# MLA latent stage: V evacuation moved to ScalarE, query rope double-buffered with its sine product on GpSimd, and adaLN matmuls of the V stage issued one step later

A Trainium2 kernel in raw Bass, reviewed for correctness before it was run.

## The reference

~~~python
import math
import jax, jax.numpy as jnp
from jax import lax
import numpy as np
D_MODEL = 1024
BATCH = 1
SEQ = 512
DEPTH = 2
N_MIXERS = 2
N_FOX = (DEPTH + 1) // 2
N_MLA = DEPTH // 2
FOX_HEADS = 16
FOX_HEAD_DIM = D_MODEL // FOX_HEADS
MLA_HEADS = 16
MLA_NOPE_DIM = D_MODEL // MLA_HEADS
MLA_ROPE_DIM = MLA_NOPE_DIM // 2
MLA_V_DIM = D_MODEL // MLA_HEADS
MLA_Q_RANK = D_MODEL // 4
MLA_KV_RANK = D_MODEL // 8
D_FF = 4 * D_MODEL
Q_BLOCK = 128
ROPE_THETA = 10000.0
NORM_EPS = 1e-6
N_MOD = 6
kernel_name = "hybrid_fox_mla_adaln_trunk"
def rms_norm(x, g):
    x32 = x.astype(jnp.float32)
    y = x32 * lax.rsqrt(jnp.mean(x32 * x32, axis=-1, keepdims=True) + NORM_EPS)
    return y.astype(x.dtype) * g
def causal_block_attention(logits_fn, v):
    S = v.shape[1]
    outs = []
    for qb in range(S // Q_BLOCK):
        q0, q1 = qb * Q_BLOCK, (qb + 1) * Q_BLOCK
        logits = logits_fn(q0, q1)
        allowed = jnp.arange(q1)[None, :] <= jnp.arange(q0, q1)[:, None]
        logits = jnp.where(allowed, logits, -jnp.inf)
        p = jax.nn.softmax(logits, axis=-1).astype(v.dtype)
        outs.append(jnp.einsum('bhqk,bkhd->bqhd', p, v[:, :q1]))
    return jnp.concatenate(outs, axis=1)
def rope_cos_sin(positions, dim):
    inv_freq = ROPE_THETA ** (-jnp.arange(0, dim, 2, dtype=jnp.float32) / dim)
    ang = positions.astype(jnp.float32)[..., None] * inv_freq
    return jnp.cos(ang), jnp.sin(ang)
def apply_rope(x, cos, sin):
    half = x.shape[-1] // 2
    x1, x2 = x[..., :half], x[..., half:]
    cos = cos.astype(x.dtype)
    sin = sin.astype(x.dtype)
    return jnp.concatenate([x1 * cos - x2 * sin, x2 * cos + x1 * sin], axis=-1)
def fox_mixer(h, w_in, b_f, w_out):
    B, S, _ = h.shape
    proj = h @ w_in
    q = proj[..., :D_MODEL].reshape(B, S, FOX_HEADS, FOX_HEAD_DIM)
    k = proj[..., D_MODEL:2 * D_MODEL].reshape(B, S, FOX_HEADS, FOX_HEAD_DIM)
    v = proj[..., 2 * D_MODEL:3 * D_MODEL].reshape(B, S, FOX_HEADS, FOX_HEAD_DIM)
    log_f = jax.nn.log_sigmoid((proj[..., 3 * D_MODEL:] + b_f).astype(jnp.float32))
    F = jnp.cumsum(log_f, axis=1).transpose(0, 2, 1)
    scale = FOX_HEAD_DIM ** -0.5
    def logits_fn(q0, q1):
        s = jnp.einsum('bqhd,bkhd->bhqk', q[:, q0:q1], k[:, :q1],
                       preferred_element_type=jnp.float32)
        return s * scale + (F[:, :, q0:q1, None] - F[:, :, None, :q1])
    o = causal_block_attention(logits_fn, v)
    return o.reshape(B, S, D_MODEL) @ w_out
def mla_mixer(h, cos, sin, w_dq, q_norm_g, w_uq, w_dkv, kv_norm_g, w_ukv, w_out):
    B, S, _ = h.shape
    cq = rms_norm(h @ w_dq, q_norm_g)
    q = (cq @ w_uq).reshape(B, S, MLA_HEADS, MLA_NOPE_DIM + MLA_ROPE_DIM)
    q_nope = q[..., :MLA_NOPE_DIM]
    q_rope = apply_rope(q[..., MLA_NOPE_DIM:], cos[:, :, None, :], sin[:, :, None, :])
    dkv = h @ w_dkv
    ckv = rms_norm(dkv[..., :MLA_KV_RANK], kv_norm_g)
    k_rope = apply_rope(dkv[..., MLA_KV_RANK:], cos, sin)
    kv = (ckv @ w_ukv).reshape(B, S, MLA_HEADS, MLA_NOPE_DIM + MLA_V_DIM)
    k_nope = kv[..., :MLA_NOPE_DIM]
    v = kv[..., MLA_NOPE_DIM:]
    scale = (MLA_NOPE_DIM + MLA_ROPE_DIM) ** -0.5
    def logits_fn(q0, q1):
        s = jnp.einsum('bqhd,bkhd->bhqk', q_nope[:, q0:q1], k_nope[:, :q1],
                       preferred_element_type=jnp.float32)
        s = s + jnp.einsum('bqhd,bkd->bhqk', q_rope[:, q0:q1], k_rope[:, :q1],
                           preferred_element_type=jnp.float32)
        return s * scale
    o = causal_block_attention(logits_fn, v)
    return o.reshape(B, S, MLA_HEADS * MLA_V_DIM) @ w_out
def sq_relu_mlp(h, w1, w2):
    a = jax.nn.relu(h @ w1)
    return (a * a) @ w2
def setup_inputs(seed: int = 0) -> dict:
    key = jax.random.key(seed)
    ks = iter(jax.random.split(key, 32))
    D = D_MODEL
    def nrm(shape, fan_in, mult=1.0):
        return jax.random.normal(next(ks), shape, jnp.float32) * (mult * fan_in ** -0.5)
    def gain(shape):
        return 1.0 + 0.02 * jax.random.normal(next(ks), shape, jnp.float32)
    x = jax.random.normal(next(ks), (BATCH, SEQ, D), jnp.float32)
    c = jax.random.normal(next(ks), (BATCH, D), jnp.float32)
    offs = jax.random.randint(next(ks), (BATCH, 1), 0, 4096, dtype=jnp.int32)
    positions = (jnp.arange(SEQ, dtype=jnp.int32)[None, :] + offs).astype(jnp.int32)
    return {
        "x": x,
        "c": c,
        "positions": positions,
        "ada_w": nrm((DEPTH, D, N_MOD * D), D),
        "ada_b": 0.02 * jax.random.normal(next(ks), (DEPTH, N_MOD * D), jnp.float32),
        "norm_mix_g": gain((DEPTH, D)),
        "norm_mlp_g": gain((DEPTH, D)),
        "fox_w_in": nrm((N_FOX, D, 3 * D + FOX_HEADS), D),
        "fox_b_f": jax.random.uniform(next(ks), (N_FOX, FOX_HEADS), jnp.float32, 2.0, 6.0),
        "fox_w_out": nrm((N_FOX, D, D), D),
        "mla_w_dq": nrm((N_MLA, D, MLA_Q_RANK), D),
        "mla_q_norm_g": gain((N_MLA, MLA_Q_RANK)),
        "mla_w_uq": nrm((N_MLA, MLA_Q_RANK, MLA_HEADS * (MLA_NOPE_DIM + MLA_ROPE_DIM)), MLA_Q_RANK),
        "mla_w_dkv": nrm((N_MLA, D, MLA_KV_RANK + MLA_ROPE_DIM), D),
        "mla_kv_norm_g": gain((N_MLA, MLA_KV_RANK)),
        "mla_w_ukv": nrm((N_MLA, MLA_KV_RANK, MLA_HEADS * (MLA_NOPE_DIM + MLA_V_DIM)), MLA_KV_RANK),
        "mla_w_out": nrm((N_MLA, MLA_HEADS * MLA_V_DIM, D), MLA_HEADS * MLA_V_DIM),
        "mlp_w1": nrm((DEPTH, D, D_FF), D),
        "mlp_w2": nrm((DEPTH, D_FF, D), D_FF),
        "final_norm_g": gain((D,)),
    }
def reference(x, c, positions, ada_w, ada_b, norm_mix_g, norm_mlp_g,
              fox_w_in, fox_b_f, fox_w_out,
              mla_w_dq, mla_q_norm_g, mla_w_uq, mla_w_dkv, mla_kv_norm_g, mla_w_ukv, mla_w_out,
              mlp_w1, mlp_w2, final_norm_g):
    cos, sin = rope_cos_sin(positions, MLA_ROPE_DIM)
    c_act = jax.nn.silu(c)
    for i in range(DEPTH):
        mod = (c_act @ ada_w[i] + ada_b[i])[:, None, :]
        sh_m, sc_m, g_m, sh_f, sc_f, g_f = jnp.split(mod, N_MOD, axis=-1)
        h = rms_norm(x, norm_mix_g[i]) * (1 + sc_m) + sh_m
        j = i // N_MIXERS
        if i % N_MIXERS == 0:
            y = fox_mixer(h, fox_w_in[j], fox_b_f[j], fox_w_out[j])
        else:
            y = mla_mixer(h, cos, sin, mla_w_dq[j], mla_q_norm_g[j], mla_w_uq[j],
                          mla_w_dkv[j], mla_kv_norm_g[j], mla_w_ukv[j], mla_w_out[j])
        x = x + g_m * y
        h = rms_norm(x, norm_mlp_g[i]) * (1 + sc_f) + sh_f
        x = x + g_f * sq_relu_mlp(h, mlp_w1[i], mlp_w2[i])
    return rms_norm(x, final_norm_g)
_drawn_inputs = setup_inputs
def setup_inputs(seed=0):
    import zlib
    import numpy as np
    out = dict(_drawn_inputs(seed))
    spreads = {}
    factors = {'norm_mix_g': 5.379,
     'norm_mlp_g': 2.74,
     'mla_q_norm_g': 8.0,
     'mla_kv_norm_g': 8.0,
     'final_norm_g': 2.887}
    for name, (base, spread) in spreads.items():
        noise = np.random.default_rng([zlib.crc32(name.encode()), seed]).standard_normal(out[name].shape)
        drawn = base * np.exp(spread * noise) if base else spread * noise
        out[name] = __import__('jax').numpy.asarray(drawn.astype(out[name].dtype))
    for name, factor in factors.items():
        out[name] = (out[name] * factor).astype(out[name].dtype)
    return out
~~~

## The kernel before

This version passed the check below.

Parts that the change does not touch are left out, as marked.

~~~python
import math
from contextlib import ExitStack
import concourse.bass as bass
from concourse import mybir
F32 = mybir.dt.float32
F32R = mybir.dt.float32r
BF16 = mybir.dt.bfloat16
I32 = mybir.dt.int32
ALU = mybir.AluOpType
ACT = mybir.ActivationFunctionType
AXX = mybir.AxisListType.X
P = 128
T = 512
D = 1024
C = D // P
TB = T // P
HEADS = 16
HD = D // HEADS
ROPE = HD // 2
PAIRS = HEADS // 2
QR, KVR = D // 4, D // 8
DFF = 4 * D
GROUPS = DFF // (C * P)
UW = 256
UNIT = C * UW
HALF = UNIT // 2
ADA_UNITS = 2 * 6 * D // UW
ADA_START = 8
EPS = 1e-6
NEG = -1e30
INV_2PI = 1 / (2 * math.pi)
ROUND = 1.5 * 2.0 ** 23
TWO_PI_PARTS = (6.28125, 0.0019340515136718750, 1.2556659146e-06)
FOX_SCALE = HD ** -0.5
MLA_SCALE = (HD + ROPE) ** -0.5
MLA_K = HD + ROPE
F_AT = 96
PTS = 384
PTH = PTS * 3 + T
U_V = 0
U_QK = U_V + 4
U_FOUT = U_QK + PAIRS
U_MLP = (U_FOUT + 4, U_FOUT + 4 + 32 + 4 + PAIRS + 4)
U_DKV = U_MLP[0] + 32
U_DQ, U_MV, U_QROPE = U_DKV + 1, U_DKV + 2, U_DKV + 3
U_MQK = U_DKV + 4
U_MOUT = U_MQK + PAIRS
N_UNITS = U_MLP[1] + 32
MQK_W = 3 * P
D_V = 0
D_FOUT = 16
D_MLP = (D_FOUT + C, D_FOUT + C + 64 + 4 + 8 + 4 + C)
D_DKV = D_MLP[0] + 64
D_DQ, D_MV, D_QROPE = D_DKV + 2, D_DKV + 4, D_DKV + 12
D_MOUT = D_DKV + 16
RING = 4
TD_FOUT = 16
TD_MLP = (TD_FOUT + C, TD_FOUT + C + 32 + 16 + C)
TD_DKV = TD_MLP[0] + 32
TD_MOUT = TD_DKV + 16
ADA_ORDER = [(layer, w) for layer in range(2) for w in ("sc_m", "sh_m", "g_m", "sh_f", "sc_f", "g_f")]
ADA_EARLY = 16
ADA_GP = (1, 4, 8, 10, 12, 14)
ADA_STEPS = (8, 7)
ADA_SLOT = (0, 1, 2, 3, 4, 5, 6, 0, 3, 4, 5, 6, 0, 3, 4, 5)
ADA_PE = (2, 6)
ADA_MM = (0, 2, 1, 3, 6, 4, 5, 7, *range(8, ADA_EARLY))
# ... lines 68 to 76 left out
CV_C = 0
CV_ADAB = CV_C + C
CV_GMIX = CV_ADAB + 2 * ADA_UNITS
CV_GMLP = CV_GMIX + 2 * C
CV_GFIN = CV_GMLP + 2 * C
CV_GQ = CV_GFIN + C
CV_GKV = CV_GQ + 2
CV_BF = CV_GKV + 1
CV_N = CV_BF + 1
CC_ID = 0
CC_MASK = CC_ID + P
CC_FREQ = CC_MASK + P
CC_EPS = CC_FREQ + 1
CC_SIGN = CC_EPS + 1
CC_N = CC_SIGN + 1
def trunk(nc, xt, pos, cvec, cconst, ada, w_v, w_qk, w_f, w_fout, w_dkv, w_dq, w_mv, w_qrope, w_mqk, w_mout, w_mlp, f_dram, yt):
    ctx = ExitStack()
    with ctx:
        def sb(name, shape, dt):
            return ctx.enter_context(nc.sbuf_tensor(name, shape, dt))
        def sem(name):
            return ctx.enter_context(nc.semaphore(name))
# ... lines 99 to 118 left out
        mod = sb("mod", [P, 2 * ADA_UNITS], F32)
        acol = sb("acol", [P, C], F32)
        adaacc = sb("adaacc", [P, 4, UW], F32)
        warm = sb("warm", [P, 1], F32)
        nmax, rsum, rinv = sb("nmax", [P, 2, 2], F32), sb("rsum", [P, 2, 2], F32), sb("rinv", [P, 2, 2], F32)
        f_rows = [kb[part][F_AT:F_AT + HEADS, :] for part in range(2)]
        wf_raw = sb("wf_raw", [P, C * HEADS], F32)
        wf_hi, wf_lo = (t[:, 0:C * HEADS].rearrange("p (c h) -> p c h", c=C) for t in (pt_hi, pt_lo))
        ps = [ctx.enter_context(nc.psum_tensor(f"ps{i}", [P, T], F32)) for i in range(8)]
        S_BANK = [[ps[0], ps[1]], [ps[2], ps[3]]]
        T_BANK = [ps[4], ps[5]]
        PQ, PK = ps[6], ps[7]
        ident = cc[:, CC_ID:CC_ID + P]
        sc = v_raw
        prob = [[pe_[:, 2 * r + s, :] for s in range(2)] for r in range(2)]
        cos_t, sin_t = adab[:, 0, :], adab[:, 1, :]
        ada_slots = [t.rearrange("p a t -> p (a t)") for t in (
            adab[:, :, :], v_raw[:, 0:4, :], pe_[:, :, :],
            *(ada_space[:, n:n + 1, :] for n in range(4)))]
        v_tok = v_raw[:, :, :].rearrange("p a t -> p (a t)").rearrange("p (b n) -> p b n", b=TB)
        def mcols(layer, what):
            at = C * ADA_ORDER.index((layer, what))
            return mod[:, at:at + C]
        s_cin, s_xin, s_posin, s_fin = sem("const_in"), sem("x_in"), sem("pos_in"), sem("wf_in")
        s_ast = [sem(f"ada_start_in{i}") for i in range(7)]
        s_ain = [sem(f"ada_in{i}") for i in range(2)]
        s_win = [sem(f"w_in{i}") for i in range(2)]
        s_whi, s_wlo = sem("w_hi_done"), sem("w_lo_done")
        s_astep = [sem("ada_step_vector"), sem("ada_step_gpsimd")]
        s_adamm, s_mod, s_warm = sem("ada_mm"), sem("mod_done"), sem("table_warm")
        s_ones, s_bf, s_csil, s_cact = sem("ones_set"), sem("bf_consts"), sem("silu_act"), sem("silu_dve")
        s_tile = sem("tile_done")
        s_tact, s_tdve = sem("tile_read_act"), sem("tile_read_dve")
        s_xup, s_sq, s_acc = sem("x_updated"), sem("square_done"), sem("square_summed")
        s_ss, s_ln, s_rstd = sem("sumsq_mm"), sem("ln_done"), sem("rstd_done")
        s_acol, s_tm, s_hhi, s_hlo = sem("acol_done"), sem("xhat_done"), sem("h_hi_done"), sem("h_lo_done")
        s_relu, s_sqr, s_ahi, s_alo = sem("relu_done"), sem("relu_squared"), sem("a_hi_done"), sem("a_lo_done")
        s_wf, s_fmm, s_fa, s_fd, s_fr = sem("wf_split"), sem("f_mm"), sem("f_act"), sem("f_dve"), sem("f_rows")
        s_score, s_max, s_exp, s_rinv, s_norm = sem("scores"), sem("rowmax"), sem("exp"), sem("rinv"), sem("normed")
        s_tr, s_pthi, s_ptlo = sem("transposed"), sem("pt_hi_done"), sem("pt_lo_done")
        s_pq, s_pk, s_qhi, s_qlo, s_khi, s_klo = (sem(n) for n in ("q_mm", "k_mm", "q_hi_done", "q_lo_done", "k_hi_done", "k_lo_done"))
        s_qx, s_kx, s_fx = ([sem(f"{n}{s}") for s in range(2)] for n in ("q_rows_in", "k_rows_in", "f_rows_in"))
        s_vhi, s_vlo, s_pv, s_ohi, s_olo = sem("v_hi_done"), sem("v_lo_done"), sem("pv_mm"), sem("o_hi_done"), sem("o_lo_done")
        s_rope, s_rpa, s_kr, s_lat = sem("rope_dve"), sem("rope_act"), sem("krope_rows"), sem("latent_raw")
        s_trig, s_triga, s_qrd, s_qra = sem("trig_dve"), sem("trig_act"), sem("qrope_dve"), sem("qrope_act")
        s_out = [sem(f"y_out{i}") for i in range(C)]
        s_fdram = sem("f_stored")
        s_zero, s_passed = sem("zero_rows"), sem("pool_waits_passed")
        s_yn = sem("y_done")
        block = ctx.enter_context(nc.Block())
        def pt(s, buf, i, n):
            at = s * PTH + P * i
            return buf[:, at:at + PTS * n].rearrange("p (j c) -> p j c", c=PTS)[:, :, 0:P]
        def after(i, r):
            return (i, 1) if r == 0 else (i + 1, 0)
        @block.sync
        def _(sp):
            def load_w(u, src, n=UNIT, narrow=False):
                for hf in range(2):
                    split = 2 * u if narrow else 2 * u + hf - 1
# ... lines 179 to 286 left out
        def _(pool):
# ... lines 288 to 297 left out
            def ada_sum(a, idx, par, buf, arrived):
# ... lines 299 to 303 left out
                for hf in range(2):
# ... lines 305 to 307 left out
                    c = cact[:, hf * C // 2:(hf + 1) * C // 2].unsqueeze(2).to_broadcast([P, C // 2, UW])
                    nc.gpsimd.tensor_tensor(wk, wk, c, ALU.mult).then_inc(s_astep[1], 1)
                    waits((s_astep[1], step + 1))
                    nc.gpsimd.tensor_tensor(w[:, 0:HALF // 2], w[:, 0:HALF // 2], w[:, HALF // 2:HALF], ALU.add).then_inc(s_astep[1], 1)
                    waits((s_astep[1], step + 2))
                    out = w[:, 0:UW] if hf else acc
                    nc.gpsimd.tensor_tensor(out, w[:, 0:UW], w[:, UW:2 * UW], ALU.add).then_inc(s_astep[1], 1)
                    step = step + 3
                waits((s_astep[1], step))
                nc.gpsimd.tensor_tensor(acc, acc, w[:, 0:UW], ALU.add).then_inc(s_astep[1], 1)
            def pair_rows(layer, i, r, more, u, n):
                gp = PAIRS * layer + 2 * i + r
                def norm(st):
                    for s in range(2):
# ... lines 322 to 329 left out
                        waits((s_rinv, 4 * gp + st + 1), before)
                        nc.gpsimd.tensor_scalar(pr, pr, rinv[:, st % 2, s:s + 1], 1.0, ALU.mult, ALU.mult).then_inc(s_norm, 1)
                waits((s_vhi, gp + 1), (s_norm, 8 * gp) if layer == 0 else (s_wlo, 2 * u))
                nc.gpsimd.tensor_tensor(vs_lo[:], v_tok[:, :, bass.ds(P * (2 * i + r), P)], vs_hi[:].bitcast(F32), ALU.subtract).then_inc(s_vlo, 1)
                if layer == 0:
                    norm(0)
                    norm(1)
                if more:
                    slot = r
                    for hf in range(2):
                        a, b = hf * (n // 2), (hf + 1) * (n // 2)
                        waits((s_whi, 2 * u + hf + 1), (s_wlo, 2 * u + 1) if hf else (s_norm, 8 * gp + 4) if layer == 0 else (s_vlo, gp + 1))
                        nc.gpsimd.tensor_tensor(w_lo[:, slot, a:b], w_raw[:, a:b], w_hi[:, slot, a:b].bitcast(F32), ALU.subtract).then_inc(s_wlo, 1)
                if layer == 0:
                    norm(2)
                    norm(3)
            pool.wait_ge(s_zero, 2)
            pool.wait_ge(s_cact, 3)
            for a in ADA_GP:
                idx, slot = ada_own(a)[1], ADA_SLOT[a]
                uses = 16 * sum(ADA_SLOT[b] == slot for b in range(a + 1))
                ada_sum(a, idx, idx % 2, ada_slots[slot], lambda hf: (s_ast[slot], uses))
            for layer, u0, n, then in ((0, U_QK, UNIT, U_FOUT), (1, U_MQK, MQK_W, U_MOUT)):
                waits((s_astep[1], 7 * (6 + 24 * layer)))
                with pool.Fori(0, 3) as i:
                    for r in range(2):
                        pair_rows(layer, i, r, True, u0 + 2 * i + r + 2, n)
                pair_rows(layer, 3, 0, True, then, UNIT)
                pair_rows(layer, 3, 1, False, then + 1, None)
                if layer == 0:
                    waits((s_norm, 8 * PAIRS))
                    with pool.Fori(0, GROUPS) as g:
                        for k in range(6):
                            a = 24 + 6 * g + k
                            ada_sum(a, 6 + 6 * g + k, k % 2, ada_slots[0], lambda hf: (s_ain[hf], 16 * (a - ADA_EARLY + 1)))
        @block.scalar
        def _(act):
            def split_hi(u, n=UNIT, used=None):
                if used is not None:
                    act.wait_ge(*used)
                for hf in range(2):
                    a, b = hf * (n // 2), (hf + 1) * (n // 2)
                    act.wait_ge(s_win[hf], 16 * u + 16)
                    nc.scalar.activation(w_hi[:, slot_of[0], a:b], w_raw[:, a:b], ACT.Copy).then_inc(s_whi, 1)
                slot_of[0] ^= 1
            slot_of = [0]
            def rstd(out, width, k):
# ... lines 377 to 379 left out
                act.wait_ge(s_ss, k + 1)
                nc.scalar.activation(out, T_BANK[1][:], ACT.Ln, bias=cc[:, CC_EPS:CC_EPS + 1], scale=1.0 / width).then_inc(s_ln, 1)
                act.wait_ge(s_ln, k + 1)
                nc.scalar.activation(out, out, ACT.Exp, scale=-0.5).then_inc(s_rstd, 1)
            def squares(n, c):
                if c >= 2:
                    act.wait_ge(s_acc, 6 * n + max(1, c - 2))
                nc.scalar.activation(sc[:, 4 + c % 2, :], x[:, c, :], ACT.Square).then_inc(s_sq, 1)
            def h_chunks(n, layer, what):
                sh = mcols(layer, what)
                for c in range(C):
                    act.wait_ge(s_tm, C * n + c + 1)
                    nc.scalar.activation(h_hi[:, c, :], sc[:, 4 + c % 2, :], ACT.Identity, bias=sh[:, c:c + 1]).then_inc(s_hhi, 1)
            act.wait_ge(s_cin, 32)
            act.wait_ge(s_ones, 1)
            nc.scalar.activation(ctmp[:, 0, :], cv[:, CV_C:CV_C + C], ACT.Exp, scale=-1.0).then_inc(s_csil, 1)
            nc.scalar.activation(id_b[:], ident, ACT.Copy).then_inc(s_bf, 1)
            nc.scalar.activation(mask_b[:], cc[:, CC_MASK:CC_MASK + P], ACT.Copy).then_inc(s_bf, 1)
            act.wait_ge(s_xin, 16)
            for c in range(C):
                squares(0, c)
            act.wait_ge(s_fin, 16)
            nc.scalar.activation(wf_hi[:, :, :].rearrange("p c h -> p (c h)"), wf_raw[:], ACT.Copy).then_inc(s_wf, 1)
            split_hi(0)
            rstd(sc[:, 7, :], D, 0)
# ... lines 405 to 505 left out
            def out_proj(layer, u0, d, td):
                n = 2 * layer + 1
                for k in range(4):
                    split_hi(u0 + k + 1, used=(s_tile, d + 2 * k) if k else (s_pk, PAIRS * (layer + 1)))
                    for c in (2 * k, 2 * k + 1):
                        act.wait_ge(s_tdve, td + c + 1)
                        squares(n, c)
                rstd(sc[:, 7, :], D, n + 2 * (n > 2))
                h_chunks(n, layer, "sh_f")
            def mlp_group(layer, g, last, after_u):
                base = 32 * layer + 8 * g
                for k in range(8):
# ... lines 518 to 522 left out
                    if layer == 0 and last and k == 7:
                        act.wait_ge(s_trig, 8)
                        nc.scalar.activation(sin_t, adab[:, 2, :], ACT.Sin).then_inc(s_triga, 1)
                        act.wait_ge(s_trig, 12)
                        nc.scalar.activation(cos_t, adab[:, 3, :], ACT.Sin).then_inc(s_triga, 1)
                    for j in (2 * k, 2 * k + 1):
                        if k < 4:
                            act.wait_ge(s_tile, D_MLP[layer] + 16 * g + j + 1)
                            nc.scalar.activation(sc[:, j % 2, :], ps[j % RING][:], ACT.Relu).then_inc(s_tact, 1)
                            act.wait_ge(s_sqr, base + j + 1)
                            nc.scalar.activation(o_hi[:, j, :], sc[:, 2 + j % 2, :], ACT.Copy).then_inc(s_ahi, 1)
                        elif last:
                            c = j - 8
                            act.wait_ge(s_tdve, TD_MLP[layer] + 8 * g + c + 1)
                            squares(2 * layer + 2, c)
            def mlp(layer, after_u):
# ... lines 539 to 547 left out
            ckv_raw, cq_raw, cq_n = prob[0][0], (prob[0][1], prob[1][0]), (prob[0][0], prob[1][1])
            act.wait_ge(s_tdve, TD_DKV + 1)
            nc.scalar.activation(sc[:, 4, :], ckv_raw, ACT.Square).then_inc(s_rpa, 1)
            act.wait_ge(s_kr, 3)
            nc.scalar.activation(qa[0][0:ROPE, :], sc[0:ROPE, 1, :], ACT.Copy).then_inc(s_rpa, 1)
            rstd(sc[:, 6, :], KVR, 3)
            split_hi(U_MV, D, used=(s_tile, D_DQ))
            act.wait_ge(s_rope, 1)
            nc.scalar.activation(o_hi[:, 7, :], sc[:, 5, :], ACT.Copy).then_inc(s_rpa, 1)
            act.wait_ge(s_kr, 4)
            for s in range(2):
                nc.scalar.activation(ka[s][HD:MLA_K, :], qa[0][0:ROPE, :].bitcast(F32), ACT.Copy).then_inc(s_rpa, 1)
                nc.scalar.activation(kb[s][HD:MLA_K, :], qa[1][0:ROPE, :].bitcast(F32), ACT.Copy).then_inc(s_rpa, 1)
            for k in range(2):
                act.wait_ge(s_tdve, TD_DKV + 3 + k)
                nc.scalar.activation(adab[:, 2 + k, :], cq_raw[k], ACT.Square).then_inc(s_rpa, 1)
            rstd(adab[:, 3, :], QR, 4)
            for k in range(2):
                act.wait_ge(s_rope, 4 + k)
                nc.scalar.activation(h_hi[:, k, :], cq_n[k], ACT.Copy).then_inc(s_rpa, 1)
            split_hi(U_QROPE, 2 * T, used=(s_tile, D_MV))
            split_hi(U_MQK, MQK_W, used=(s_tile, D_QROPE))
            for k in range(TB):
                act.wait_ge(s_qra, 3 * k + 3)
                nc.scalar.activation(h_hi[:, 2 + k, :], adab[:, 2, :], ACT.Copy, scale=MLA_SCALE).then_inc(s_rpa, 1)
            latent_layer()
            out_proj(1, U_MOUT, D_MOUT, TD_MOUT)
            mlp(1, None)
            rstd(prob[0][0], D, 6)
        @block.vector
        def _(dve):
            slot_of = [0]
            def split_lo(u, n=UNIT):
                for hf in range(2):
                    a, b = hf * (n // 2), (hf + 1) * (n // 2)
                    dve.wait_ge(s_whi, 2 * u + hf + 1)
                    nc.vector.tensor_tensor(w_lo[:, slot_of[0], a:b], w_raw[:, a:b], w_hi[:, slot_of[0], a:b].bitcast(F32),
                                            ALU.subtract).then_inc(s_wlo, 1)
                slot_of[0] ^= 1
            def ada_sum(a, idx, par, k0=0, k1=C):
# ... lines 588 to 592 left out
                for k in range(k0, k1):
                    if early and k == 0:
                        dve.wait_ge(s_ast[slot], 16 * sum(ADA_SLOT[b] == slot for b in range(a + 1)))
                    elif not early and k % 4 == 0:
                        dve.wait_ge(s_ain[k // 4], 16 * (a - ADA_EARLY + 1))
                    w = ada_slots[slot][:, k * UW:(k + 1) * UW]
                    acc = adaacc[:, par, :]
                    if k == 0:
                        nc.vector.tensor_scalar(acc, w, cact[:, 0:1], None, ALU.mult).then_inc(s_astep[0], 1)
                    else:
                        dve.wait_ge(s_astep[0], 8 * idx + k)
                        nc.vector.scalar_tensor_tensor(out=acc, in0=w, scalar=cact[:, k:k + 1], in1=acc,
                                                       op0=ALU.mult, op1=ALU.add).then_inc(s_astep[0], 1)
            def ada_early(a):
                idx = ada_own(a)[1]
                ada_sum(a, idx, idx % 2)
            def ada_add(a, n=1, bank=ps[7]):
                dve.wait_ge(s_adamm, a + n)
                nc.vector.tensor_tensor(mod[:, bass.ds(2 * a, 2 * n)], bank[:, 0:2 * n], cv[:, bass.ds(CV_ADAB + 2 * a, 2 * n)],
                                        ALU.add).then_inc(s_mod, n)
            def sum_square(n, c):
                if c in (0, C - 1):
# ... lines 615 to 618 left out
                a = sc[:, 4, :] if c == 1 else sc[:, 6, :]
                nc.vector.tensor_tensor(sc[:, 6, :], a, sc[:, 4 + c % 2, :], ALU.add).then_inc(s_acc, 1)
            def gain_col(n, gain, layer, what, mods):
                dve.wait_ge(s_mod, mods)
                nc.vector.scalar_tensor_tensor(out=acol[:], in0=mcols(layer, what), scalar=1.0, in1=cv[:, gain:gain + C],
                                               op0=ALU.add, op1=ALU.mult).then_inc(s_acol, 1)
            def h_chunks(n, layer, what, rk):
                sh = mcols(layer, what)
                def lo(c):
                    dve.wait_ge(s_hhi, C * n + c + 1)
                    nc.vector.scalar_tensor_tensor(out=h_lo[:, c, :], in0=sc[:, 4 + c % 2, :], scalar=sh[:, c:c + 1],
                                                   in1=h_hi[:, c, :].bitcast(F32), op0=ALU.add, op1=ALU.subtract).then_inc(s_hlo, 1)
                dve.wait_ge(s_rstd, rk + 1)
                dve.wait_ge(s_acol, n + 1)
                for c in range(C):
                    if c >= 2:
                        dve.wait_ge(s_hlo, C * n + c - 1)
                    nc.vector.scalar_tensor_tensor(out=sc[:, 4 + c % 2, :], in0=x[:, c, :], scalar=acol[:, c:c + 1], in1=sc[:, 7, :],
                                                   op0=ALU.mult, op1=ALU.mult).then_inc(s_tm, 1)
                    if c >= 1:
                        lo(c - 1)
                lo(C - 1)
            dve.wait_ge(s_csil, 1)
            nc.vector.tensor_scalar(ctmp[:, 1, :], ctmp[:, 0, :], 1.0, None, ALU.add).then_inc(s_cact, 1)
            dve.wait_ge(s_cact, 1)
            nc.vector.reciprocal(ctmp[:, 2, :], ctmp[:, 1, :]).then_inc(s_cact, 1)
            dve.wait_ge(s_cact, 2)
            nc.vector.tensor_tensor(cact[:], ctmp[:, 2, :], cv[:, CV_C:CV_C + C], ALU.mult).then_inc(s_cact, 1)
            dve.wait_ge(s_cact, 3)
            for a in (0, 3):
# ... lines 649 to 654 left out
            split_lo(0)
            ada_early(7)
            dve.wait_ge(s_wf, 1)
            nc.vector.tensor_tensor(wf_lo[:, :, :].rearrange("p c h -> p (c h)"), wf_raw[:],
                                    wf_hi[:, :, :].rearrange("p c h -> p (c h)").bitcast(F32), ALU.subtract).then_inc(s_wf, 1)
            ada_add(4, 4, ps[6])
            h_chunks(0, 0, "sh_m", 0)
            for n in range(4):
                split_lo(n + 1)
                for tk in range(TB):
                    dve.wait_ge(s_tile, D_V + 4 * n + tk + 1)
                    nc.vector.tensor_copy(v_tok[:, tk, n * UW:(n + 1) * UW], ps[tk][:, 0:UW]).then_inc(s_tdve, 1)
                    a = ADA_START + 2 * n
                    if tk == 0:
                        ada_early(a + 1)
                    if tk == 3:
                        ada_add(a, 2 if n < 3 else 1)
            z, za, ze, zl = (pe_[F_AT:F_AT + HEADS, k, :] for k in range(4))
            dve.wait_ge(s_fa, 4)
            nc.vector.tensor_scalar(ze, z, 0.0, None, ALU.min).then_inc(s_fd, 1)
            dve.wait_ge(s_fd, 1)
            nc.vector.tensor_tensor(ze, ze, zl, ALU.subtract).then_inc(s_fd, 1)
            dve.wait_ge(s_fd, 2)
            nc.vector.tensor_tensor_scan(za, ze, ze, 0.0, ALU.add, ALU.bypass).then_inc(s_fd, 1)
            dve.wait_ge(s_fr, 1)
            nc.vector.scalar_tensor_tensor(out=f_rows[1], in0=za, scalar=-1.0, in1=f_rows[0].bitcast(F32),
                                           op0=ALU.mult, op1=ALU.subtract).then_inc(s_fr, 1)
            def q_lo(layer, gp):
                scale = FOX_SCALE if layer == 0 else MLA_SCALE
                for s in range(2):
                    dve.wait_ge(s_qhi, 2 * gp + s + 1)
                    out = qa[s][HD:P, :] if layer == 0 else qb[s][0:HD, :]
                    nc.vector.scalar_tensor_tensor(out=out, in0=PQ[s * HD:(s + 1) * HD, :], scalar=scale, in1=qa[s][0:HD, :].bitcast(F32),
                                                   op0=ALU.mult, op1=ALU.subtract).then_inc(s_qlo, 1)
            def k_lo(layer, gp):
                for s in range(2):
                    dve.wait_ge(s_khi, 2 * gp + s + 1)
                    nc.vector.tensor_tensor(kb[s][0:HD, :], PK[s * HD:(s + 1) * HD, :], ka[s][0:HD, :].bitcast(F32), ALU.subtract).then_inc(s_klo, 1)
            def maxes(gp, st):
                for s in range(2):
# ... lines 695 to 700 left out
            def pt_los(gp, st):
                for s in range(2):
                    dve.wait_ge(s_pthi, 2 * (4 * gp + st) + s + 1)
                    nc.vector.tensor_tensor(pt(s, pt_lo, st, st + 1), T_BANK[s][:, 0:P * (st + 1)].rearrange("p (j c) -> p j c", c=P),
                                            pt(s, pt_hi, st, st + 1).bitcast(F32), ALU.subtract).then_inc(s_ptlo, 1)
            def attn(layer, i, r, more, a):
                gp = PAIRS * layer + 2 * i + r
# ... lines 708 to 826 left out
            def trig_tables():
# ... lines 828 to 832 left out
                nc.vector.tensor_scalar(r, k, cc[:, CC_FREQ:CC_FREQ + 1], None, ALU.mult).then_inc(s_trig, 1)
                dve.wait_ge(s_trig, 2)
                nc.vector.tensor_scalar(k, r, INV_2PI, ROUND, ALU.mult, ALU.add).then_inc(s_trig, 1)
                dve.wait_ge(s_trig, 3)
                nc.vector.tensor_scalar(k, k, ROUND, None, ALU.subtract).then_inc(s_trig, 1)
                for n, part in enumerate(TWO_PI_PARTS):
                    dve.wait_ge(s_trig, 4 + n)
                    nc.vector.scalar_tensor_tensor(out=r, in0=k, scalar=-part, in1=r, op0=ALU.mult, op1=ALU.add).then_inc(s_trig, 1)
                dve.wait_ge(s_trig, 7)
                nc.vector.tensor_scalar(r, r, pi, -pi, ALU.min, ALU.max).then_inc(s_trig, 1)
                dve.wait_ge(s_trig, 8)
                nc.vector.tensor_scalar(k, r, 0.5 * math.pi, None, ALU.add).then_inc(s_trig, 1)
                dve.wait_ge(s_trig, 9)
                nc.vector.tensor_scalar(cos_t, k, math.pi, -2 * math.pi, ALU.is_gt, ALU.mult).then_inc(s_trig, 1)
                dve.wait_ge(s_trig, 10)
                nc.vector.tensor_tensor(k, k, cos_t, ALU.add).then_inc(s_trig, 1)
                dve.wait_ge(s_trig, 11)
                nc.vector.tensor_scalar(k, k, pi, -pi, ALU.min, ALU.max).then_inc(s_trig, 1)
                dve.wait_ge(s_triga, 1)
                nc.vector.tensor_scalar(sin_t, sin_t, cc[:, CC_SIGN:CC_SIGN + 1], None, ALU.mult).then_inc(s_trig, 1)
            def mlp(layer, after_u):
                with dve.Fori(0, GROUPS - 1) as g:
# ... lines 855 to 864 left out
            krot, ksum = sc[0:ROPE, 0, :], sc[0:ROPE, 1, :]
            dve.wait_ge(s_tile, D_DKV + 1)
            nc.vector.tensor_copy(ckv_raw, ps[0][:]).then_inc(s_tdve, 1)
            dve.wait_ge(s_tile, D_DKV + 2)
            nc.vector.stream_shuffle(krot, ps[1][0:ROPE, :], swap).then_inc(s_kr, 1)
            dve.wait_ge(s_triga, 2)
            nc.vector.tensor_tensor(ksum, ps[1][0:ROPE, :], cos_t[0:ROPE, :], ALU.mult).then_inc(s_tdve, 1)
            dve.wait_ge(s_kr, 1)
            dve.wait_ge(s_trig, 13)
            nc.vector.tensor_tensor(krot, krot, sin_t[0:ROPE, :], ALU.mult).then_inc(s_kr, 1)
            dve.wait_ge(s_kr, 2)
            dve.wait_ge(s_tdve, TD_DKV + 2)
            nc.vector.tensor_tensor(ksum, ksum, krot, ALU.add).then_inc(s_kr, 1)
            dve.wait_ge(s_rstd, 4)
            nc.vector.scalar_tensor_tensor(out=sc[:, 5, :], in0=ckv_raw, scalar=cv[:, CV_GKV:CV_GKV + 1], in1=sc[:, 6, :],
                                           op0=ALU.mult, op1=ALU.mult).then_inc(s_rope, 1)
            dve.wait_ge(s_rpa, 2)
            nc.vector.tensor_tensor(qa[1][0:ROPE, :], ksum, qa[0][0:ROPE, :].bitcast(F32), ALU.subtract).then_inc(s_kr, 1)
            split_lo(U_MV, D)
            dve.wait_ge(s_rpa, 3)
            nc.vector.tensor_tensor(o_lo[:, 7, :], sc[:, 5, :], o_hi[:, 7, :].bitcast(F32), ALU.subtract).then_inc(s_rope, 1)
            for k in range(2):
                dve.wait_ge(s_tile, D_DQ + 1 + k)
                nc.vector.tensor_copy(cq_raw[k], ps[2 + k][:]).then_inc(s_tdve, 1)
            def v_tile(n):
                tk, half = n // 2, n % 2
                dve.wait_ge(s_tile, D_MV + n + 1)
                nc.vector.tensor_copy(v_tok[:, tk, half * T:(half + 1) * T], ps[n % RING][:]).then_inc(s_tdve, 1)
            v_tile(0)
            dve.wait_ge(s_rpa, 9)
            nc.vector.tensor_tensor(adab[:, 2, :], adab[:, 2, :], adab[:, 3, :], ALU.add).then_inc(s_rope, 1)
            for n in range(1, 5):
                v_tile(n)
            dve.wait_ge(s_rstd, 5)
            for k in range(2):
                nc.vector.scalar_tensor_tensor(out=cq_n[k], in0=cq_raw[k], scalar=cv[:, CV_GQ + k:CV_GQ + k + 1], in1=adab[:, 3, :],
                                               op0=ALU.mult, op1=ALU.mult).then_inc(s_rope, 1)
            for k in range(2):
                dve.wait_ge(s_rpa, 10 + k)
                nc.vector.tensor_tensor(h_lo[:, k, :], cq_n[k], h_hi[:, k, :].bitcast(F32), ALU.subtract).then_inc(s_rope, 1)
            for n in range(5, 8):
                v_tile(n)
            split_lo(U_QROPE, 2 * T)
            split_lo(U_MQK, MQK_W)
            for k in range(TB):
                a, b = adab[:, 2, :], adab[:, 3, :]
                dve.wait_ge(s_tile, D_QROPE + k + 1)
                nc.vector.stream_shuffle(b, ps[k][:], swap).then_inc(s_qra, 1)
                if k:
                    dve.wait_ge(s_qrd, k)
                nc.vector.tensor_tensor(a, ps[k][:], cos_t, ALU.mult).then_inc(s_tdve, 1)
                dve.wait_ge(s_qra, 3 * k + 1)
                nc.vector.tensor_tensor(b, b, sin_t, ALU.mult).then_inc(s_qra, 1)
                dve.wait_ge(s_tdve, TD_DKV + 13 + k)
                dve.wait_ge(s_qra, 3 * k + 2)
                nc.vector.tensor_tensor(a, a, b, ALU.add).then_inc(s_qra, 1)
                dve.wait_ge(s_rpa, 12 + k)
                nc.vector.scalar_tensor_tensor(out=h_lo[:, 2 + k, :], in0=a, scalar=MLA_SCALE, in1=h_hi[:, 2 + k, :].bitcast(F32),
                                               op0=ALU.mult, op1=ALU.subtract).then_inc(s_qrd, 1)
            latent_layer()
            out_proj(1, U_MOUT, D_MOUT)
            mlp(1, None)
            dve.wait_ge(s_rstd, 7)
            for c in range(C):
                nc.vector.scalar_tensor_tensor(out=sc[:, c, :], in0=x[:, c, :], scalar=cv[:, CV_GFIN + c:CV_GFIN + c + 1], in1=prob[0][0],
                                               op0=ALU.mult, op1=ALU.mult).then_inc(s_yn, 1)
        @block.tensor
        def _(pe):
            def product(out, lhs, rhs, start, stop):
                nc.tensor.matmul(out, lhs[0], rhs[0], start=start, stop=False)
                nc.tensor.matmul(out, lhs[1], rhs[0], start=False, stop=False)
                return nc.tensor.matmul(out, lhs[0], rhs[1], start=False, stop=stop)
            def w_view(slot, kc, n):
                return [w[:, slot, 0:kc * n].rearrange("p (k n) -> p k n", k=kc) for w in (w_hi, w_lo)]
            def w_ready(u):
                pe.wait_ge(s_wlo, 2 * u + 2)
            def bank_free(first, n, td):
                pe.wait_ge(s_tdve, td + n - 3)
            def ada_mm(a, own, idx, par, col=0, bank=ps[7]):
                pe.wait_ge(s_astep[own], ADA_STEPS[own] * (idx + 1))
                if col == 0 and not (isinstance(a, int) and a < ADA_START):
# ... lines 946 to 949 left out
                mm.then_inc(s_adamm, 1)
            def ada_early(a, col, bank=ps[7]):
                own, idx = ada_own(a)
                ada_mm(a, own, idx, idx % 2, col, bank)
# ... lines 954 to 976 left out
            for n in range(4):
                w = w_view(n % 2, C, UW)
                w_ready(U_V + n)
                def part(tk, k):
                    return product(ps[tk][:, 0:UW], [h[:, k, tk * P:(tk + 1) * P] for h in (h_hi, h_lo)],
                                   [v[:, k, :] for v in w], k == 0, k == C - 1)
                if n == 0:
                    for k in range(C):
                        pe.wait_ge(s_hlo, k + 1)
                        for tk in range(TB):
                            mm = part(tk, k)
                            if k == C - 1:
                                mm.then_inc(s_tile, 1)
                for tk in range(TB):
                    if n:
                        pe.wait_ge(s_tdve, 4 * n + tk - RING + 1)
                        for k in range(C):
                            mm = part(tk, k)
                        mm.then_inc(s_tile, 1)
                    if tk == 2:
                        ada_early(ADA_START + 2 * n, 0)
                        if n < 3:
                            ada_early(ADA_START + 2 * n + 1, 2)
            pe.wait_ge(s_wf, 2)
            for k in range(C):
                mm = product(T_BANK[0][0:HEADS, :], [w[:, k, :] for w in (wf_hi, wf_lo)], [h[:, k, :] for h in (h_hi, h_lo)],
                             k == 0, k == C - 1)
            mm.then_inc(s_fmm, 1)
            def q_part(layer, slot, k0, k1):
                if layer == 0:
                    w, n, at = w_view(slot, C, UW), C, 0
                else:
                    w, n, at = w_view(slot, 3, P), 2, 0
                for k in range(k0, min(k1, n)):
                    mm = product(PQ[:], [v[:, k, at:at + P] for v in w], [h[:, k, :] for h in (h_hi, h_lo)], k == 0, k == n - 1)
                    if k == n - 1:
                        mm.then_inc(s_pq, 1)
            def k_part(layer, slot, k0, k1):
# ... lines 1015 to 1248 left out
def kernel(**inputs):
# ... lines 1250 to 1294 left out
    for name, arr in feeds.items():
        arr = np.ascontiguousarray(arr)
        arrays[name + "_dram"] = arr
        args[name] = nc.dram_tensor(name + "_dram", arr.shape, mybir.dt.from_np(arr.dtype), kind="ExternalInput").ap()
    args["yt"] = nc.dram_tensor("yt_dram", (P, C, T), F32, kind="ExternalOutput").ap()
    args["f_dram"] = nc.dram_tensor("f_rows_dram", (HEADS, 2, T), F32, kind="Internal").ap()
# ... lines 1301 to 1305 left out
~~~

## The change

The change takes work off VectorE in the stretch before the MLA attention. ScalarE now copies the eight V tiles out of PSUM. GpSimd does the rope's sine product, and two `(a, b)` buffer pairs in `rope_ab` let VectorE start the next query chunk while GpSimd and ScalarE finish the previous one. In the first layer's V stage, the adaLN matmuls and their bias adds move one weight unit later, so that TensorE does not wait for adaLN sums that are still being formed.

~~~diff
--- before.py
+++ after.py
@@ -130,8 +130,9 @@
         PQ, PK = ps[6], ps[7]
         ident = cc[:, CC_ID:CC_ID + P]
         sc = v_raw
         prob = [[pe_[:, 2 * r + s, :] for s in range(2)] for r in range(2)]
+        rope_ab = ((adab[:, 2, :], adab[:, 3, :]), (prob[0][0], prob[0][1]))
         cos_t, sin_t = adab[:, 0, :], adab[:, 1, :]
         ada_slots = [t.rearrange("p a t -> p (a t)") for t in (
             adab[:, :, :], v_raw[:, 0:4, :], pe_[:, :, :],
             *(ada_space[:, n:n + 1, :] for n in range(4)))]
@@ -159,9 +160,10 @@
         s_pq, s_pk, s_qhi, s_qlo, s_khi, s_klo = (sem(n) for n in ("q_mm", "k_mm", "q_hi_done", "q_lo_done", "k_hi_done", "k_lo_done"))
         s_qx, s_kx, s_fx = ([sem(f"{n}{s}") for s in range(2)] for n in ("q_rows_in", "k_rows_in", "f_rows_in"))
         s_vhi, s_vlo, s_pv, s_ohi, s_olo = sem("v_hi_done"), sem("v_lo_done"), sem("pv_mm"), sem("o_hi_done"), sem("o_lo_done")
         s_rope, s_rpa, s_kr, s_lat = sem("rope_dve"), sem("rope_act"), sem("krope_rows"), sem("latent_raw")
-        s_trig, s_triga, s_qrd, s_qra = sem("trig_dve"), sem("trig_act"), sem("qrope_dve"), sem("qrope_act")
+        s_trig, s_triga = sem("trig_dve"), sem("trig_act")
+        s_qrd, s_qra, s_qsin, s_qadd = sem("qrope_done"), sem("qrope_swapped"), sem("qrope_sin"), sem("qrope_added")
         s_out = [sem(f"y_out{i}") for i in range(C)]
         s_fdram = sem("f_stored")
         s_zero, s_passed = sem("zero_rows"), sem("pool_waits_passed")
         s_yn = sem("y_done")
@@ -350,8 +352,17 @@
                 uses = 16 * sum(ADA_SLOT[b] == slot for b in range(a + 1))
                 ada_sum(a, idx, idx % 2, ada_slots[slot], lambda hf: (s_ast[slot], uses))
             for layer, u0, n, then in ((0, U_QK, UNIT, U_FOUT), (1, U_MQK, MQK_W, U_MOUT)):
                 waits((s_astep[1], 7 * (6 + 24 * layer)))
+                if layer == 1:
+                    pool.wait_ge(s_trig, 13)
+                    for k in range(TB):
+                        b = rope_ab[k % 2][1]
+                        if k:
+                            pool.wait_ge(s_qsin, k)
+                        pool.wait_ge(s_qra, k + 1)
+                        nc.gpsimd.tensor_tensor(b, b, sin_t, ALU.mult).then_inc(s_qsin, 1)
+                    pool.wait_ge(s_qsin, TB)
                 with pool.Fori(0, 3) as i:
                     for r in range(2):
                         pair_rows(layer, i, r, True, u0 + 2 * i + r + 2, n)
                 pair_rows(layer, 3, 0, True, then, UNIT)
@@ -560,17 +571,26 @@
                 nc.scalar.activation(kb[s][HD:MLA_K, :], qa[1][0:ROPE, :].bitcast(F32), ACT.Copy).then_inc(s_rpa, 1)
             for k in range(2):
                 act.wait_ge(s_tdve, TD_DKV + 3 + k)
                 nc.scalar.activation(adab[:, 2 + k, :], cq_raw[k], ACT.Square).then_inc(s_rpa, 1)
+            def v_tile(n):
+                act.wait_ge(s_tile, D_MV + n + 1)
+                nc.scalar.activation(v_tok[:, n // 2, (n % 2) * T:(n % 2 + 1) * T], ps[n % RING][:], ACT.Copy).then_inc(s_tdve, 1)
+            v_tile(0)
+            v_tile(1)
+            split_hi(U_QROPE, 2 * T, used=(s_tile, D_MV))
             rstd(adab[:, 3, :], QR, 4)
+            v_tile(2)
+            v_tile(3)
             for k in range(2):
                 act.wait_ge(s_rope, 4 + k)
                 nc.scalar.activation(h_hi[:, k, :], cq_n[k], ACT.Copy).then_inc(s_rpa, 1)
-            split_hi(U_QROPE, 2 * T, used=(s_tile, D_MV))
+            for n in range(4, 8):
+                v_tile(n)
             split_hi(U_MQK, MQK_W, used=(s_tile, D_QROPE))
             for k in range(TB):
-                act.wait_ge(s_qra, 3 * k + 3)
-                nc.scalar.activation(h_hi[:, 2 + k, :], adab[:, 2, :], ACT.Copy, scale=MLA_SCALE).then_inc(s_rpa, 1)
+                act.wait_ge(s_qadd, k + 1)
+                nc.scalar.activation(h_hi[:, 2 + k, :], rope_ab[k % 2][0], ACT.Copy, scale=MLA_SCALE).then_inc(s_rpa, 1)
             latent_layer()
             out_proj(1, U_MOUT, D_MOUT, TD_MOUT)
             mlp(1, None)
             rstd(prob[0][0], D, 6)
@@ -666,10 +686,11 @@
                     nc.vector.tensor_copy(v_tok[:, tk, n * UW:(n + 1) * UW], ps[tk][:, 0:UW]).then_inc(s_tdve, 1)
                     a = ADA_START + 2 * n
                     if tk == 0:
                         ada_early(a + 1)
-                    if tk == 3:
-                        ada_add(a, 2 if n < 3 else 1)
+                    if tk == 2 and n:
+                        ada_add(a - 2, 2)
+            ada_add(ADA_EARLY - 2)
             z, za, ze, zl = (pe_[F_AT:F_AT + HEADS, k, :] for k in range(4))
             dve.wait_ge(s_fa, 4)
             nc.vector.tensor_scalar(ze, z, 0.0, None, ALU.min).then_inc(s_fd, 1)
             dve.wait_ge(s_fd, 1)
@@ -885,43 +906,40 @@
             nc.vector.tensor_tensor(o_lo[:, 7, :], sc[:, 5, :], o_hi[:, 7, :].bitcast(F32), ALU.subtract).then_inc(s_rope, 1)
             for k in range(2):
                 dve.wait_ge(s_tile, D_DQ + 1 + k)
                 nc.vector.tensor_copy(cq_raw[k], ps[2 + k][:]).then_inc(s_tdve, 1)
-            def v_tile(n):
-                tk, half = n // 2, n % 2
-                dve.wait_ge(s_tile, D_MV + n + 1)
-                nc.vector.tensor_copy(v_tok[:, tk, half * T:(half + 1) * T], ps[n % RING][:]).then_inc(s_tdve, 1)
-            v_tile(0)
             dve.wait_ge(s_rpa, 9)
             nc.vector.tensor_tensor(adab[:, 2, :], adab[:, 2, :], adab[:, 3, :], ALU.add).then_inc(s_rope, 1)
-            for n in range(1, 5):
-                v_tile(n)
+            split_lo(U_QROPE, 2 * T)
             dve.wait_ge(s_rstd, 5)
             for k in range(2):
                 nc.vector.scalar_tensor_tensor(out=cq_n[k], in0=cq_raw[k], scalar=cv[:, CV_GQ + k:CV_GQ + k + 1], in1=adab[:, 3, :],
                                                op0=ALU.mult, op1=ALU.mult).then_inc(s_rope, 1)
             for k in range(2):
                 dve.wait_ge(s_rpa, 10 + k)
                 nc.vector.tensor_tensor(h_lo[:, k, :], cq_n[k], h_hi[:, k, :].bitcast(F32), ALU.subtract).then_inc(s_rope, 1)
-            for n in range(5, 8):
-                v_tile(n)
-            split_lo(U_QROPE, 2 * T)
             split_lo(U_MQK, MQK_W)
-            for k in range(TB):
-                a, b = adab[:, 2, :], adab[:, 3, :]
-                dve.wait_ge(s_tile, D_QROPE + k + 1)
-                nc.vector.stream_shuffle(b, ps[k][:], swap).then_inc(s_qra, 1)
+            def rope_lo(k):
+                dve.wait_ge(s_rpa, 12 + k)
+                nc.vector.scalar_tensor_tensor(out=h_lo[:, 2 + k, :], in0=rope_ab[k % 2][0], scalar=MLA_SCALE,
+                                               in1=h_hi[:, 2 + k, :].bitcast(F32), op0=ALU.mult, op1=ALU.subtract).then_inc(s_qrd, 1)
+            dve.wait_ge(s_tdve, TD_DKV + 12)
+            for k in range(TB + 1):
+                if k < TB:
+                    a, b = rope_ab[k % 2]
+                    dve.wait_ge(s_tile, D_QROPE + k + 1)
+                    nc.vector.stream_shuffle(b, ps[k][:], swap).then_inc(s_qra, 1)
+                    if k >= 2:
+                        rope_lo(k - 2)
+                        dve.wait_ge(s_qrd, k - 1)
+                    nc.vector.tensor_tensor(a, ps[k][:], cos_t, ALU.mult).then_inc(s_tdve, 1)
                 if k:
-                    dve.wait_ge(s_qrd, k)
-                nc.vector.tensor_tensor(a, ps[k][:], cos_t, ALU.mult).then_inc(s_tdve, 1)
-                dve.wait_ge(s_qra, 3 * k + 1)
-                nc.vector.tensor_tensor(b, b, sin_t, ALU.mult).then_inc(s_qra, 1)
-                dve.wait_ge(s_tdve, TD_DKV + 13 + k)
-                dve.wait_ge(s_qra, 3 * k + 2)
-                nc.vector.tensor_tensor(a, a, b, ALU.add).then_inc(s_qra, 1)
-                dve.wait_ge(s_rpa, 12 + k)
-                nc.vector.scalar_tensor_tensor(out=h_lo[:, 2 + k, :], in0=a, scalar=MLA_SCALE, in1=h_hi[:, 2 + k, :].bitcast(F32),
-                                               op0=ALU.mult, op1=ALU.subtract).then_inc(s_qrd, 1)
+                    a, b = rope_ab[(k - 1) % 2]
+                    dve.wait_ge(s_tdve, TD_DKV + 12 + k)
+                    dve.wait_ge(s_qsin, k)
+                    nc.vector.tensor_tensor(a, a, b, ALU.add).then_inc(s_qadd, 1)
+            rope_lo(TB - 2)
+            rope_lo(TB - 1)
             latent_layer()
             out_proj(1, U_MOUT, D_MOUT)
             mlp(1, None)
             dve.wait_ge(s_rstd, 7)
@@ -992,12 +1010,12 @@
                         pe.wait_ge(s_tdve, 4 * n + tk - RING + 1)
                         for k in range(C):
                             mm = part(tk, k)
                         mm.then_inc(s_tile, 1)
-                    if tk == 2:
-                        ada_early(ADA_START + 2 * n, 0)
-                        if n < 3:
-                            ada_early(ADA_START + 2 * n + 1, 2)
+                    if tk == 1 and n:
+                        ada_early(ADA_START + 2 * n - 2, 0)
+                        ada_early(ADA_START + 2 * n - 1, 2)
+            ada_early(ADA_EARLY - 2, 0)
             pe.wait_ge(s_wf, 2)
             for k in range(C):
                 mm = product(T_BANK[0][0:HEADS, :], [w[:, k, :] for w in (wf_hi, wf_lo)], [h[:, k, :] for h in (h_hi, h_lo)],
                              k == 0, k == C - 1)
~~~

## The check

The check is the build for the chip, then a run in the instruction-level simulator with its race detector on. The run must end, and the outputs must be finite and agree with the reference within bounds. The ways it can end:

A. it passes
B. a data race: two accesses to the same memory (SBUF, PSUM or DRAM) that nothing orders, a PSUM bank conflict among them
C. a semaphore race: a wait that different increments can meet, or an increment or clear that is not ordered with a wait and can change what the wait sees
D. deadlock or hang: instructions wait on each other for ever, whether the build finds the cycle, the simulator stops, or the run times out
E. NaN or inf turns up in an output or on the way
F. wrong values: finite, but they differ from the reference by more than the check allows
G. a read of memory that was never written or still holds another tile's data, or an access out of bounds
H. the build refuses the kernel: no space, an operand or instruction that the hardware rules do not allow, or a check of the builder such as low-precision accumulation
I. the chip stops the program with an error

## The review, before the run

**Rope buffers (highest risk).** Write A0/B0 for `adab[:, 2]`/`adab[:, 3]` and A1/B1 for `prob[0][0]`/`prob[0][1]`. The VectorE order is:
- k=0: shuffle→B0 (`s_qra` 1), A0=ps0·cos.
- k=1: shuffle→B1, A1=ps1·cos, wait `s_qsin` 1, add(0): A0+=B0 (`s_qadd` 1).
- k=2: wait `s_tile`, shuffle→B0, then `rope_lo(0)`, wait `s_qrd` 1, A0=ps2·cos, add(1).
- k=3: wait `s_tile`, shuffle→B1, then `rope_lo(1)`, and so on.

A is guarded. `rope_lo(k-2)` waits `s_rpa`, so ScalarE's read is finished, and `dve.wait_ge(s_qrd, k - 1)` completes VectorE's own read before A is rewritten.

B is not guarded. At k=2 the shuffle overwrites B0, which add(0), the VectorE instruction just before it, reads. The only wait between them is `dve.wait_ge(s_tile, D_QROPE + k + 1)`. That projection tile depends on latent operands, weights and free banks, not on `s_qadd`. The same happens at k=3 between add(1) and the shuffle into B1.

In the old loop, `rope_lo(k-1)` preceded the next shuffle. Its `s_rpa` wait went through ScalarE's wait on the add, so B was covered transitively. The new loop puts the shuffle ahead of that chain, and no VectorE instruction waits on `s_qadd` directly.

Whether program order on one engine is enough for write-after-read decides the case. The kernel does not rely on it elsewhere. `h_chunks` waits `s_hlo` for VectorE's own previous read before it rewrites `sc[:, 4 + c % 2, :]`, and the old rope waited `s_qrd` before rewriting `a`. The Trainium skill's VectorE page says the drain is no data-visibility fence; what it measured is read-after-write. A detector that needs semaphore order would report this pair.

**First use of A1/B1.** They alias `cq_n[0]` and `cq_raw[0]`. ScalarE's reads are covered by `s_rpa` 9 to 11. VectorE's `h_lo` read should be covered by `s_tile`, because the projection needs that data. Safe.

**GpSimd.** It waits `s_trig` 13 for `sin_t`, then `s_qra` k+1. Its increments are serialized by `s_qsin`. VectorE waits `s_qsin` k before each add, so GpSimd's old write is done before the next shuffle.

**Reuse of `prob` in attention.** The first exp should need VectorE's row maxima, issued after `rope_lo(TB - 1)`. Likely safe.

**`s_tdve`, now incremented by two engines.** VectorE makes counts TD_DKV+1..4. ScalarE waits for +4, then makes +5..+12. VectorE waits for +12 before making +13..+16. The order is total, and `bank_free` values keep their meaning.

**`v_tok` over `sc`.** V tile n lands in `sc[n]`. krot and ksum are finished by `s_kr` 4, `sc[5]` by the V projection's operand dependency, and `sc[6]` by `s_rope` 1. ScalarE's later reads of V follow its `s_qadd` waits, which follow VectorE's +12 wait. Safe.

**Other counts.** `s_rpa` still ends at 15, `s_rope` at 7, `s_qrd` at 4. Weight splits keep unit order, and U_QROPE's slot is released by `s_tile` ≥ D_MV.

**Deadlock.** ScalarE evacuates V tiles 0 and 1 before `rstd(..., QR, 4)`. TensorE can then reach tile index 5, so its sum-of-squares matmul must be issued before tile 6. That code is not shown, and it leaves a small risk.

**adaLN move.** The matmul order stays 8..14: pairs at n=1,2,3, then 14 after the loop. Adds follow at tk=2, and the last one keeps its old VectorE position. Accumulator reuse closes: 13 needs matmul 9 (n=1), and 15 needs 11 (n=2). The `ps[7]` pairs still alternate through `s_adamm` and, by the form of the code, `s_mod`.

**Numerics.** The arithmetic is unchanged: the same products and adds, some on other engines.

Least trust: `nc.vector.stream_shuffle(b, ps[k][:], swap)` at k ≥ 2.

A 0.33, B 0.53, C 0.03, D 0.06, E 0.01, F 0.02, G 0.01, H 0.01, I 0.00
Forecast: B.

## The result

The version failed with a data race.

~~~text
RaceCondition: Single-core race (core 0)
WRITE(adab) without proper synchronization with prior op READ(adab) which is DVE instruction #697, but this WRITE is only synchronized with DVE instructions through #694.
Prior Instruction I-5028 : DVE TensorTensor wait:S[qrope_sin]>=1 out=[dt.float32@adab_set+1024:[[2048, 128], [1, 512]]] in=[dt.float32@adab_set+1024:[[2048, 128], [1, 512]], dt.float32@adab_set+1536:[[2048, 128], [1, 512]]] op=AluOpType.add  update:S[qrope_added]++1
Current Instruction I-5030 : DVE StreamShuffle wait:S[tile_done]>=103 out=[dt.float32@adab_set+1536:[[2048, 128], [1, 512]]] in=[dt.float32@ps2_set:[[512, 128], [1, 512]]] mask=(16, 17, 18, 19, 20, 21, 22, 23, 24, 25, 26, 27, 28, 29, 30, 31, 0, 1, 2, 3, 4, 5, 6, 7, 8, 9, 10, 11, 12, 13, 14, 15)  update:S[qrope_swapped]++1
~~~

## The repair

A later version passed the same check. Against the failing version:

~~~diff
--- before.py
+++ after.py
@@ -920,18 +920,20 @@
             split_lo(U_MQK, MQK_W)
             def rope_lo(k):
                 dve.wait_ge(s_rpa, 12 + k)
                 nc.vector.scalar_tensor_tensor(out=h_lo[:, 2 + k, :], in0=rope_ab[k % 2][0], scalar=MLA_SCALE,
                                                in1=h_hi[:, 2 + k, :].bitcast(F32), op0=ALU.mult, op1=ALU.subtract).then_inc(s_qrd, 1)
             dve.wait_ge(s_tdve, TD_DKV + 12)
             for k in range(TB + 1):
                 if k < TB:
                     a, b = rope_ab[k % 2]
+                    if k >= 2:
+                        dve.wait_ge(s_qadd, k - 1)
                     dve.wait_ge(s_tile, D_QROPE + k + 1)
                     nc.vector.stream_shuffle(b, ps[k][:], swap).then_inc(s_qra, 1)
                     if k >= 2:
                         rope_lo(k - 2)
                         dve.wait_ge(s_qrd, k - 1)
                     nc.vector.tensor_tensor(a, ps[k][:], cos_t, ALU.mult).then_inc(s_tdve, 1)
                 if k:
                     a, b = rope_ab[(k - 1) % 2]
                     dve.wait_ge(s_tdve, TD_DKV + 12 + k)
~~~

## Why

**The fault.** The new rope loop rewrites a `b` buffer that its own previous VectorE instruction reads, and the one semaphore wait between the two, on `s_tile`, does not cover that read. `rope_ab[0]` is `(adab[:, 2, :], adab[:, 3, :])`, used for even chunks.

The VectorE instructions of the loop come in this order:
- k=0: shuffle into `adab[:, 3]`, then the cosine product into `adab[:, 2]`.
- k=1: shuffle into `prob[0][1]`, cosine product into `prob[0][0]`, waits, then the add of chunk 0: `nc.vector.tensor_tensor(a, a, b, ALU.add).then_inc(s_qadd, 1)`. This add reads `adab[:, 3]`.
- k=2: `dve.wait_ge(s_tile, D_QROPE + k + 1)`, then `nc.vector.stream_shuffle(b, ps[k][:], swap)`, which writes `adab[:, 3]`.

The message names this pair. `D_QROPE` is 16 + 8 + 64 + 12 = 100, so at k=2 the wait is for 103, and the input is `ps2`; the tool prints `wait:S[tile_done]>=103` and `ps2_set`. The prior instruction waits for `S[qrope_sin]>=1`, which of VectorE's instructions only the add issued in trip k=1 does. Its second input and the shuffle's output are both at `adab_set+1536`, which is row 3 of `adab`.

The add is VectorE instruction #697 and the shuffle is ordered only after #694. Counting backwards, and taking the count to cover compute instructions only, #696 is the cosine product of chunk 1, #695 its shuffle and #694 the cosine product of chunk 0. That fits the last self-wait, `dve.wait_ge(s_tdve, TD_DKV + 12 + k)`, which at k=1 covers exactly the product of chunk 0. The tool does not print the counting rule, so this is an inference.

Nothing later helps. The wait for `s_tile` carries TensorE's progress, and by the tool's account it brings no completion of the add. `rope_lo(k - 2)` does wait for `s_rpa`, and ScalarE raises it to the awaited count only after its `act.wait_ge(s_qadd, k + 1)` for that older chunk, but the wait stands after the shuffle. It therefore protects `a` and comes too late for `b`. The old loop had one pair of buffers and placed the `s_rpa` wait of chunk k before the shuffle of chunk k+1, so the add was known to be complete by then.

**The repair.** Its two added lines put `dve.wait_ge(s_qadd, k - 1)` in front of the shuffle for k ≥ 2. At k=2 it waits for 1, the increment of the add of chunk 0. At k=3 it waits for 2, the add of chunk 1, which protects `prob[0][1]` in the same way. Each awaited add comes earlier in VectorE's own program, so the wait adds no cycle.

This is a real completion order between the read and the write, so it cures the missing order. All the other printed lines of the repair are context. The ScalarE evacuation of V, the shared `s_tdve`, the GpSimd sine product and the moved adaLN work are the same in the repaired version, which passed, so none of them by itself makes the check fail.

**Not settled.** The run reports one pair. The same pattern at k=3, between the add of chunk 1 and the shuffle into `prob[0][1]`, follows from the code but was not reported. Whether the outputs of the failing version would have been right is not shown.

## On a chip

Whether a chip would return wrong data is not settled: the Trainium skill's VectorE page says that a next instruction that is not held starts before the earlier one has finished, and by its rule this shuffle is not held, since its operands and those of the VectorE instructions just before it start at partition 0 and the add takes no pointer scalar. What that page measures as stale is a read after a write; it gives no measurement for a write in one VectorE instruction after a read in an earlier one, so what is shown is the checker's objection.

## The review in hindsight

The review named the fault and chose the right letter. The deciding step was to write out VectorE's order for k=0 to 3 with each buffer pair named, and then to ask for `a` and `b` separately which wait completes the last read. That gave "At k=2 the shuffle overwrites B0, which add(0), the VectorE instruction just before it, reads." It also explained why the old loop was safe, through `s_rpa` and ScalarE's wait on the add.

It left 0.33 on passing because it was open whether program order on one engine would satisfy the detector. Its argument there, "The kernel does not rely on it elsewhere", is wider than its support: it rests on two examples, `h_chunks` and the old rope loop. Both are sound, and the old rope's `dve.wait_ge(s_qrd, k)` guards a buffer in the same loop against the same engine's earlier read.

The deadlock doubt around `rstd(..., QR, 4)` is closed by the repaired version, which leaves those lines alone and passes.

## What to carry to other kernels

When a loop is turned into a software pipeline over alternating buffers, list every buffer of the pair and find, for each rewrite, the wait that proves its last read complete; a wait that guards one buffer may stand after the rewrite of the other. Reads by the same engine count too: the detector rejected a VectorE write after a VectorE read that only program order separated. When a wait is moved or an instruction is hoisted above it, check which orders the old position supplied through other engines.
